# A change to a kernel

A Trainium2 kernel in raw Bass. Each change is traced through the code before it is run; then its result is given, and at the end why.

## The inputs

From the reference program:

~~~python
D_MODEL = 1024
BATCH = 1
SEQ = 512
DEPTH = 1
DEC_BATCH = 8
DEC_SEQ = 16
PAST_LEN = 512
CHUNK = 64
N_MEM = 256
EPS = 1e-6
GDN_HEADS = 4
GDN_DK = 128
GDN_DV = 128
GDN_CONV = 4
GDN_QK = GDN_HEADS * GDN_DK
GDN_V = GDN_HEADS * GDN_DV
GDN_CONV_DIM = 2 * GDN_QK + GDN_V
SC_DIM = 256
SC_GROUPS = 4
SC_CONV = 3
SB_HEADS = 4
SB_DH = 64
SB_W = SB_HEADS * SB_DH
SB_BLOCK = 128
D_MIX = GDN_V + SC_DIM + SB_W
IN_SIZES = (GDN_QK, GDN_QK, GDN_V, GDN_V, GDN_HEADS, GDN_HEADS,
            SC_DIM, SC_DIM, SC_DIM, SB_W, SB_W, SB_W)
D_IN = 2 * GDN_QK + 2 * GDN_V + 2 * GDN_HEADS + 3 * SC_DIM + 3 * SB_W
MEM_HEADS = 4
MEM_DH = 128
MEM_W = MEM_HEADS * MEM_DH
D_FF = 2816
FFN_CONV = 3
kernel_name = "hybrid_streaming_encoder_step"
F32 = jnp.float32
~~~

The reference program's inputs, by name, type and shape:

~~~text
x_prompt: float32 [1, 512, 1024]
x_sample: float32 [8, 16, 1024]
mem_prompt: float32 [1, 256, 1024]
state_gdn: float32 [1, 8, 4, 128, 128]
cache_gdn_conv: float32 [1, 8, 3, 1536]
cache_sc_conv: float32 [1, 8, 2, 256]
cache_sb_k: float32 [1, 8, 512, 4, 64]
cache_sb_v: float32 [1, 8, 512, 4, 64]
cache_mem_k: float32 [1, 8, 256, 4, 128]
cache_mem_v: float32 [1, 8, 256, 4, 128]
cache_ffn_conv: float32 [1, 8, 2, 2816]
norm_mix_g: float32 [1, 1024]
w_in: float32 [1, 1024, 3592]
gdn_conv_w: float32 [1, 4, 1536]
gdn_A_log: float32 [1, 4]
gdn_dt_bias: float32 [1, 4]
gdn_norm_g: float32 [1, 128]
sc_conv_w: float32 [1, 3, 256]
sc_norm_g: float32 [1, 256]
sb_norm_g: float32 [1, 256]
w_mix_out: float32 [1, 1024, 1024]
norm_mem_g: float32 [1, 1024]
mem_in_norm_g: float32 [1, 1024]
w_mq: float32 [1, 1024, 512]
w_mk: float32 [1, 1024, 512]
w_mv: float32 [1, 1024, 512]
mq_norm_g: float32 [1, 128]
mk_norm_g: float32 [1, 128]
w_mo: float32 [1, 512, 1024]
norm_ffn_g: float32 [1, 1024]
w_gate: float32 [1, 1024, 2816]
w_up: float32 [1, 1024, 2816]
ffn_conv_w: float32 [1, 3, 2816]
w_down: float32 [1, 2816, 1024]
~~~

## The kernel

This version passes the check below. Parts that the changes do not touch are left out, as marked.

~~~python
import concourse.bass as bass
from concourse import mybir
from contextlib import ExitStack
import math
F32 = mybir.dt.float32
F32R = mybir.dt.float32r
ALU = mybir.AluOpType
ACT = mybir.ActivationFunctionType
AX = mybir.AxisListType
P = 128
D_MODEL, SEQ, DEC_BATCH, DEC_SEQ, PAST_LEN = 1024, 512, 8, 16, 512
KD = D_MODEL // P
TOK = SEQ + DEC_BATCH * DEC_SEQ
PT = SEQ // P
NT = TOK // P
HALF = TOK // 2
N_MEM, EPS = 256, 1e-6
HEADS, DK = 4, 128
GDN_DIM = 3 * HEADS * DK
SC_DIM, SB_W, SB_DH = 256, 256, 64
D_IN = 3592
D_FF = 2816
FT = D_FF // P
GAB = 2048
SCOL = GAB + 2 * HEADS
CKCOL = SCOL + 3 * SC_DIM + SB_W
PAD = 3
RMAX = 60.0
RING = 6
BLK = 2048
LEVELS = 7
BLOCK = 64
LM_RING = 12
X_PARTS = 4
SAMPLE_LEVELS = 4
LANE_SIZES = (("w8", 64), ("cacheT", 288), ("cacheS", 32), ("gmk", 128), ("gcw", 48), ("scw", 6), ("gout", 8), ("gmq", 1),
              ("dtb", 4), ("alog", 4))
LANE_AT = {}
LANES = 0
for _name, _n in LANE_SIZES:
    LANE_AT[_name] = (LANES, _n)
    LANES += _n
SCRATCH = 1024
EARLY = 1152
ARENA = 16512
R0 = ARENA
R1 = R0 + NT * D_MODEL * 4
R2 = R1 + 2 * KD * TOK * 4
RF = R2 + 5 * BLK * 4
R3 = R2 + 6 * BLK * 4
CQ = R3 + 16 * TOK * 4
KT = CQ + 2 * TOK * 4
YB = KT + 2 * TOK * 4
TILE = 2048
DEEP = 4
# ... lines 56 to 62 stand in the diff
    ctx = ExitStack()
    with ctx:
        at_r5 = [R5]
        def at(name, shape, offset, dt=F32):
            return nc.alloc_sbuf_tensor_at(name, shape, dt, offset=offset)
        def keep(name, shape, dt=F32):
            n = 4
            for s in shape[1:]:
                n *= s
            t = at(name, shape, at_r5[0], dt)
            at_r5[0] += (n + 31) // 32 * 32
            return t
        def sem(name):
            return ctx.enter_context(nc.semaphore(name))
        def spread(ap, axis, shape):
            return ap.unsqueeze(axis).to_broadcast(shape)
        xres = at("xres", [P, NT, D_MODEL], R0)
        mhi = at("mhi", [P, KD, N_MEM], EARLY, F32R)
        memT = at("memT", [P, KD, N_MEM], RF)
        mlo = at("mlo", [P, KD, N_MEM], RF, F32R)
        scr = [at(f"scr{n}", [P, HEADS, P], R0 + 2048 * n) for n in range(10)]
        att_a = [at(f"att_a{n}", [P, 640], R0 + 5152 * n) for n in range(DEEP)]
        att_m = [at(f"att_m{n}", [P, 648], R0 + 5152 * n + 2560 if n < 3 else MEMV) for n in range(DEEP)]
        att_t = [t[:, 0:640] for t in att_m]
        hhi = at("hhi", [P, KD, TOK], R1, F32R)
        hlo = at("hlo", [P, KD, TOK], R1 + KD * TOK * 4, F32R)
        junk_mk = at("junk_mk", [P, HEADS, P], R3)
        SLOT = (EARLY, EARLY + 4096, EARLY + 8192, MEMV - 4096, RF, RF + 4096,
                R3 + 12 * TOK * 4, R3 + 12 * TOK * 4 + 4096)
        kTs = [at(f"kTs{n}", [P, 2, 512], SLOT[(0, 1, 4, 5)[n % 4]]) for n in range(DEC_BATCH)]
        vraw = [at(f"vraw{n}", [P, 4, 256], SLOT[(2, 3, 6, 7)[n % 4]]) for n in range(DEC_BATCH)]
        qbl = at("qbl", [P, 2, DEC_BATCH, 32], EARLY + 12288)
        ovs = [at(f"ovs{n}", [P, P], EARLY + 14336 + 512 * n) for n in range(2)]
        XT = [at(f"XT{n}", [P, HEADS, P], EARLY + TILE * n) for n in range(NT)]
        qkD = [at(f"qkD{n}", [P, HEADS, P], EARLY + TILE * (NT + n) if n < 2 else RF + TILE * (n - 2)) for n in range(NT)]
        LT = [at(f"LT{n}", [P, HEADS, P], R5 + TILE * n) for n in range(NT)]
        BT = TILE // 2
        XTb = [at(f"XTb{n}", [P, HEADS, BLOCK], R0 + TILE * (1, 1, 3, 3, 5)[n] + BT * (n % 2)) for n in range(NT)]
        Xb = [at(f"Xb{n}", [P, HEADS, BLOCK], MEMV - 4096 + BT * n if n < PT else R0 + TILE * 5 + BT) for n in range(NT)]
        lmb = [at(f"lmb{n}", [P, HEADS, BLOCK], MEMV + BT * n if n < PT else CQ + BT * (n - PT)) for n in range(LM_RING)]
        stS = at("stS", [P, DEC_BATCH, HEADS, P], R1 + 20480)
        stP = [at(f"stP{n}", [P, HEADS, P], R1 + 20480 + 16384 + 2048 * n) for n in range(2)]
        mkraw = [at(f"mkraw{n}", [P, 2, 512], R1 + 12288 + 4096 * n if n < 7 else EARLY) for n in range(DEC_BATCH)]
        kmT = [at(f"kmT{n}", [P, HEADS, N_MEM], EARLY + 4096 * n if n < 3 else R5 + 3328 + 4096 * (n - 3) if n < 5
                  else R1 + 4096 * (n - 5)) for n in range(DEC_BATCH)]
        vmask = [at(f"vmask{n}", [P, DEC_BATCH, P], R5 + 4096 * n) for n in range(2)]
        apart_q, apart_w = [at("apart_q", [P, 2, HEADS, P], R1), at("apart_w", [P, 2, HEADS, P], R1 + 2 * TILE)]
        smp_vn, smp_o = [at(f"smp{n}", [P, HEADS, P], R1 + TILE * (4 + n)) for n in range(2)]
        rsrc = [at(f"rsrc{n}", [P, HEADS, P], CQ + TILE * n) for n in range(2)]
        sqG = [at(f"sqG{n}", [P, TOK], CQ + TOK * 4 * n) for n in range(2)]
        rG = [at(f"rG{n}", [P, TOK], KT + TOK * 4 * n) for n in range(2)]
        mxhi = at("mxhi", [P, KD, TOK], R3 + 4 * TOK * 4, F32R)
        mxlo = at("mxlo", [P, KD, TOK], R1, F32R)
        sqA = [at(f"sqA{n}", [P, TOK], EARLY + 2560 * n if n < 4 else RF + 2560 * (n - 4) if n < 7 else SLOT[3]) for n in range(8)]
        sumrow = at("sumrow", [P, TOK], EARLY + 4 * 2560)
        qdiag = [at(f"qdiag{n}", [P, HEADS, P], EARLY + TILE * n) for n in range(2)]
        gT = at("gT", [P, TOK], YB)
        sqM = [at(f"sqM{n}", [P, TOK], R3 + 30720 + 2560 * n) for n in range(HEADS)]
        qrow = at("qrow", [P, TOK], R3 + 30720 + 2560 * HEADS)
        wraw = [at(f"wraw{n}", [P, BLK], R2 + BLK * 4 * n) for n in range(3)]
        wlo = [at(f"wlo{n}", [P, BLK], R2 + BLK * 4 * n, F32R) for n in range(3)]
        whi_gate = at("whi_gate", [P, BLK], EARLY + 4096, F32R)
        whi = [at(f"whi{n}", [P, BLK], R2 + BLK * 4 * (3 + n), F32R) for n in range(2)]
        qkvz = at("qkvz", [P, 16, TOK], R3)
        cq = at("cq", [P, 2, TOK], CQ)
        cq_odd = [at(f"cq_odd{n}", [P, SEQ], o) for n, o in enumerate((R0 + 18016, R3 + 38912))]
        yb = at("yb", [P, 2, TOK], YB)
        kT = at("kT", [P, 2, TOK], KT)
        xT = at("xT", [P, KD, TOK], R3)
        sqx = [at(f"sqx{n}", [P, 2, TOK], EARLY + 5120 * n) for n in range(3)]
        xhi = at("xhi", [P, KD, TOK], R0, F32R)
        xlo = at("xlo", [P, KD, TOK], R3 + KD * TOK * 4, F32R)
        SQX = (0, 1, 2, 1)
        mrow = [at(f"mrow{n}", [P, D_MODEL], CQ + 4096 * n) for n in range(2)]
        rx = at("rx", [P, TOK], YB)
        rcol = at("rcol", [P, NT], YB + TOK * 4)
        qm = at("qm", [P, HEADS, TOK], R3)
        omhi = at("omhi", [P, HEADS, TOK], R3 + 10240, F32R)
        omlo = at("omlo", [P, HEADS, TOK], R3 + 20480, F32R)
        gmem = at("gmem", [P, D_MODEL], R3 + 30720)
# ... lines 143 to 182 left out
        T_AT = {"gate": (R0, R0 + 6144), "up": (RF, at_ones)}
# ... lines 184 to 234 left out
        s = {n: sem(n) for n in (
# ... lines 236 to 244 left out
            "quarters", "s_raw", "s_hi", "s_lo", *[f"t{n}_{k}" for n in ("raw", "hi", "lo") for k in ("gate", "up")],
# ... lines 246 to 309 left out
        def gu_block(kind, j):
            return B_GU[j][1 if kind == "up" else 0]
        def seventh(kind, j):
            return j - SEVEN[kind][0] + 1
# ... lines 314 to 334 left out
        SEVEN_BLOCKS = {gu_block(kind, j): (kind, j) for kind in SEVEN for j in SEVEN[kind]}
# ... lines 336 to 362 left out
        def _(pe):
# ... lines 364 to 1073 left out
            across_half(("gate", 0), B_GU[0][0], 0)
            turn_norm3(4)
            across_half(("up", 0), B_GU[0][1], 0)
# ... lines 1077 to 1079 left out
            across_half(("gate", 0), B_GU[0][0], 1)
            across_half(("up", 0), B_GU[0][1], 1)
            def seven(kind, j):
# ... lines 1083 to 1100 left out
                first = kind == "gate" and seventh(kind, j) == 1
# ... lines 1102 to 1113 left out
                use[name, 1, 1] = use[name, 1, 0] if kind == "up" else use[name, "p5"]
                ends[i] = ("bank", (name, 1, 0))
            for j in range(1, FT // 2):
                for kind in ("gate", "up"):
                    if j in SEVEN[kind]:
# ... lines 1119 to 1259 left out
        def _(pool):
# ... lines 1261 to 1324 left out
            for l in range(LEVELS):
                up = lmask[:, l + 1, :] if l < LEVELS - 1 else uptri[:, :]
                link(G.tensor_tensor(lmask[:, l, :], up, lmask[:, l, :], ALU.subtract))
# ... lines 1328 to 1332 left out
                link(G.tensor_tensor(newi[:, 0:16], newi[:, 0:16], newi[:, 16 * q:16 * q + 16], ALU.add))
            link(G.tensor_copy(newm[0:64, 96:112], newi[0:64, 0:16]))
            link(G.tensor_copy(newm[64:P, 112:128], newi[64:P, 0:16]))
            G.tensor_scalar(newi[:, :], newm[:, :], -1.0, 1.0, ALU.mult, ALU.add).then_inc(s["consts"], 1)
            past = [n for n in range(NI) if not is_sample(n)]
            for n in past:
                evacuated(pool, ("z", n, 0))
                for t, v in ((att_a, 0.0), (att_m, 1.0)):
                    own = t[n % DEEP][:, 512:640]
                    ins = sel(out=own, in_=own, compare_op=ALU.is_ge, fill=v, base=-1, pattern=[[-1, P]], channel_multiplier=1)
                ins.then_inc(s["past_ready"], 1)
            def decays(i):
                pool.wait_ge(s["dt_ready"], i + 1)
                if i >= 2:
                    pool.wait_ge(s["lt_ready"], i - 1)
                G.tensor_tensor(scr[8 + i % 2][:, :, :], scr[4 + i % 2][:, :, :],
                                spread(tri(i)[:, :], 1, [P, HEADS, P]), ALU.mult).then_inc(s["dtu_ready"], 1)
            def level_mask(n):
                l, i = LM_ORDER[n]
                if n >= LM_RING:
                    filled(pool, ("Y",) + LM_ORDER[n - LM_RING])
                G.tensor_tensor(lmb[n % LM_RING][:, :, :], LTb[i][:, :, :], spread(lmask[:, l, upper], 1, [P, HEADS, BLOCK]),
                                ALU.mult).then_inc(s["lm_ready"], 1)
            filled(pool, ("z", NI - 1, 0))
            decays(0)
            for i in range(NT):
                if i + 1 < NT:
                    decays(i + 1)
                else:
                    filled(pool, ("grow", PT))
                    for n in range(PT, PT + 2):
                        level_mask(n)
                pool.wait_ge(s["lb_ready"], i + 1)
                link(G.tensor_tensor(XTb[i][:, :, :], LTb[i][:, :, :], spread(lmask[:, 0, upper], 1, [P, HEADS, BLOCK]), ALU.mult))
                G.tensor_tensor(XTb[i][:, :, :], spread(bident[:, :], 1, [P, HEADS, BLOCK]), XTb[i][:, :, :], ALU.subtract)\
                    .then_inc(s["xt0_ready"], 1)
                if i < PT:
                    level_mask(i)
            for n in range(PT + 2, len(LM_ORDER)):
                level_mask(n)
                if n == 15:
                    for j in range(NT):
                        ins = G.memset(XT[j][:, :, :], 0.0)
                    ins.then_inc(s["xt_zero"], 1)
            passed(pool, B_SB)
            G.memset(apart_w[:, :, :, :], 0.0)
            G.memset(apart_q[:, :, :, :], 0.0).then_inc(s["apart_zero"], 1)
            for i in B_OUT[0]:
                cut_lo(i)
            evacuated(pool, ("vn", PT))
            for h in range(HEADS):
                if h >= 2:
                    filled(pool, ("dSs", h - 2, 1))
                G.tensor_tensor(vmask[h % 2][:, :, :], spread(smp_vn[:, h, :], 1, [P, DEC_BATCH, P]),
                                spread(own8[:, :], 2, [P, DEC_BATCH, P]), ALU.mult).then_inc(s["vm_ready"], 1)
            for n, f in enumerate(GN):
                if n == 0:
                    filled(pool, ("oT", 0))
                pool.wait_ge(s["yhi_ready"], n + 1)
                G.tensor_tensor(mxlo[:, f, :], mixed(f), mxhi[:, f, :].bitcast(F32), ALU.subtract)\
                    .then_inc(s["ylo_ready"], 1)
            passed(pool, B_MV[1])
            for n in range(2):
                ins = G.memset(pz[n][:, :, :, :], 0.0)
            ins.then_inc(s["pz_ready"], 1)
            for n in range(3):
                for g in range(2):
                    evacuated(pool, ("norm3", n, g))
            for k in range(2):
                G.tensor_tensor(xq[0, k][:, :, :], quarter(hhi, 0, k).bitcast(F32), quarter(hlo, 0, k).bitcast(F32), ALU.add)\
                    .then_inc(s["quarters"], 1)
            def weight_sums(kind, j):
                i, t = gu_block(kind, j), traw[kind]
                pool.wait_ge(w_loaded[i % 3], 16 * (i // 3 + 1))
                passed(pool, gu_block(kind, j - 1))
                w = wv(wraw, i)
                G.tensor_tensor(t[:, 0], corner(w, 0, 1), corner(w, 0, 0), ALU.subtract)
                G.tensor_tensor(corner(w, 0, 1), corner(w, 1, 1), corner(w, 0, 1), ALU.subtract).then_inc(s["traw_" + kind], 1)
                pool.wait_ge(s["traw_" + kind], 2 * seventh(kind, j) - 1)
                link(G.tensor_tensor(t[:, 1], corner(w, 1, 1), t[:, 0], ALU.subtract))
# ... lines 1413 to 1419 stand in the diff
            V = nc.scalar.activation
            e = act_e
            chain = [0]
            def link(ins):
                chain[0] += 1
                ins.then_inc(s["act_chain"], 1)
                e.wait_ge(s["act_chain"], chain[0])
            def cut_hi(i):
                e.wait_ge(w_loaded[i % 3], 16 * (i // 3 + 1))
                if i == B_GU[0][0]:
                    filled(e, ("ms", PT, 1))
                elif i >= 2:
                    passed(e, i - 2)
                kind, j = SEVEN_BLOCKS.get(i, (None, 0))
                if kind:
                    e.wait_ge(s["traw_" + kind], 2 * seventh(kind, j) - 1)
                V(wv(whi, i), wv(wraw, i), ACT.Copy).then_inc(s["w_hi_ready"], 1)
                if kind:
                    e.wait_ge(s["traw_" + kind], 2 * seventh(kind, j))
                    V(thi[kind][:, :, :, :], traw[kind][:, :, :, :], ACT.Copy).then_inc(s["thi_" + kind], 1)
            def rstd(col, n=1, width=D_MODEL, sem="rstd_ready"):
                link(V(stat[:, 1, col:col + n], stat[:, 0, col:col + n], ACT.Ln, bias=epsc[:, :], scale=1.0 / width))
                V(stat[:, 2, col:col + n], stat[:, 1, col:col + n], ACT.Exp, scale=-0.5).then_inc(s[sem], 1)
            def hi_part(kind, n, dst):
                for g in range(2):
                    b = filled(e, (kind, n, g))
                    V(dst[:, :, half64(g)], eighths(b), ACT.Copy).then_inc(s["h_hi_ready"], 1)
            LN_EXP = "natural_log_exp_and_others"
            e.preload_act_table_set(LN_EXP)
            e.wait_ge(s["eps_ready"], 1)
            e.wait_ge(s["gains_loaded"], 16)
            def token_hi(p):
                e.wait_ge(s[f"x_loaded{p}"], 16)
                for k in (2 * p, 2 * p + 1):
                    V(xhi[:, k, :], xT[:, k, :], ACT.Copy, scale=gains[:, 0, k:k + 1]).then_inc(s["xhi_ready"], 1)
            def token_square(p):
                if p == 3:
                    e.wait_ge(s["sqs_ready"], 2)
                V(sqx[SQX[p]][:, :, :], xT[:, 2 * p:2 * p + 2, :], ACT.Square).then_inc(s["sqx_ready"], 1)
            token_hi(0)
            e.wait_ge(w_loaded[0], 16)
            V(whi[0][:, BLK // 2:BLK], wraw[0][:, BLK // 2:BLK], ACT.Copy).then_inc(s["w_hi_ready"], 1)
            token_square(0)
            token_hi(1)
            token_square(1)
            token_hi(2)
            token_hi(3)
            cut_hi(1)
            token_square(2)
            token_square(3)
            cut_hi(B_CQ)
            for h in range(2):
                b = filled(e, ("rx", h))
                ins = V(rx[:, h * HALF:(h + 1) * HALF], bank[b][:, 0:HALF], ACT.Ln, bias=epsc[:, :], scale=1.0 / D_MODEL)
                ins.then_inc(bank_free[b], 1)
            evacuated(e, ("rx", 1))
            V(rx[:, :], rx[:, :], ACT.Exp, scale=-0.5).then_inc(s["rx_ready"], 1)
            for k in range(KD):
                e.wait_ge(s["hf_ready"], k + 1)
                V(hhi[:, k, :], xT[:, k, :], ACT.Copy).then_inc(s["hhi_ready"], 1)
            b = filled(e, ("rcol", 0))
            V(rcol[:, :], bank[b][:, 0:8 * NT].rearrange("p (t e) -> p t e", e=8)[:, :, 0], ACT.Copy).then_inc(bank_free[b], 1)
            evacuated(e, ("rcol", 0))
            for t in range(NT):
                b = filled(e, ("ck", 0, t))
                V(ckv[:, t, :], bank[b][:, :], ACT.Copy, scale=rcol[:, t:t + 1]).then_inc(bank_free[b], 1)
            e.wait_ge(s["small_loaded"], 16)
            e.wait_ge(s["mrow_loaded"], 32)
            for n in range(2):
                ins = V(mrow[n][:, :], mrow[n][:, :], ACT.Square, accum_out=stat[:, 0, n:n + 1])
            link(ins)
            rstd(0, 2, sem="mk_rstd")
            def gate(ct):
                e.wait_ge(s["conv_done"], ct + 3)
                V(cb[ct % 2][:, PAD:PAD + TOK], qkvz[:, ct, :], ACT.Sigmoid).then_inc(s["sig_ready"], 1)
            def conv_half(ct, key, h):
                t = cb[ct % 2]
                b = filled(e, key)
                if h == 0:
                    V(t[:, PAD:PAD + HALF], bank[b][:, 0:HALF], ACT.Copy).then_inc(bank_free[b], 1)
# ... lines 1500 to 1574 left out
            for u, (name, i, c, h) in enumerate(UNITS):
# ... lines 1576 to 1600 left out
                if h == 1 and ct >= 1:
                    gate(ct - 1)
# ... lines 1603 to 1608 left out
            gate(11)
# ... lines 1610 to 1838 left out
            def act_hi(n):
# ... lines 1840 to 1842 left out
                elif n >= LEAD:
                    filled(e, (("up", FT // 2 - 1), 1, 1))
                else:
                    passed(e, gu_block("gate", SEVEN["gate"][-1]))
                evacuated(e, (("up", k // 2), k % 2, 0))
                evacuated(e, (("up", k // 2), k % 2, 1))
                V(act_slots(n)[0], act[:, k, :], ACT.Copy).then_inc(s["ahi_ready"], 1)
            def first_tap(ct):
                t, out, w = cb[ct % 2], act[:, ct, :], fcw[:, ct, 0:1]
                for h in range(2):
                    evacuated(e, (("gate", ct // 2), ct % 2, h))
# ... lines 1854 to 1862 left out
            for j in range(FT // 2):
                if j in SEVEN["gate"]:
                    first_copy("gate", j, v1)
# ... lines 1866 to 1868 left out
                if j > 0:
                    cut_hi(gu_block("up", j))
                for c in range(2):
                    ct = 2 * j + c
                    if j in SEVEN["gate"]:
# ... lines 1874 to 1877 left out
                    if ct == 0:
                        for c0 in range(2):
                            conv_half(c0, (("gate", 0), c0, 0), 0)
                        norm_hi("norm3", 4)
                        for c0 in range(2):
                            conv_half(c0, (("gate", 0), c0, 1), 1)
                    elif ct >= 2:
                        to_conv(ct, [(("gate", j), c, h) for h in range(2)])
                if j in SEVEN["up"]:
                    first_copy("up", j, u1)
# ... lines 1888 to 1895 left out
                if j == 0:
                    filled(e, (("gate", 0), 1, 1))
# ... lines 1898 to 1913 left out
        def _(dve):
# ... lines 1915 to 2417 left out
            def weight_sums(kind, j):
# ... lines 2419 to 2421 left out
                if kind == "gate" and seventh(kind, j) == 1:
# ... lines 2423 to 2447 left out
            def up_rest(j):
                name = ("up", j)
# ... lines 2450 to 2465 left out
            def gate_conv(ct):
                for h in range(2):
                    evacuated(dve, (("gate", ct // 2), ct % 2, h))
                taken = ct - 2 * SEVEN["gate"][0] + 1 if ct // 2 in SEVEN["gate"] else None
                conv(cb[ct % 2], act[:, ct, :], fcw[:, ct, :], 3, fcst[:, ct, :], 2, taken).then_inc(s["ffn_conv"], 1)
            def gate_rest(j):
                name = ("gate", j)
# ... lines 2473 to 2476 left out
                for c, h, t in ((0, 0, v1), (0, 1, v3), (1, 0, v2)):
                    b = filled(dve, (name, c, h))
                    to_conv(c, h, t, b).then_inc(bank_free[b], 1)
                    if (c, h) == (0, 1) and j in SEVEN["up"]:
                        weight_sums_lo("up", j)
                if j + 1 in SEVEN["gate"]:
                    weight_sums("gate", j + 1)
# ... lines 2484 to 2486 left out
            for j in range(FT // 2):
                if j in SEVEN["gate"]:
                    add_p6(("gate", j), v1, v2)
                if j > 0:
                    cut_lo(gu_block("up", j))
                if j in SEVEN["gate"]:
                    add_p7(("gate", j), v2, v3)
                if j in SEVEN["up"] and j not in SEVEN["gate"]:
                    weight_sums_lo("up", j)
                if j in SEVEN["gate"]:
                    gate_rest(j)
                else:
# ... lines 2499 to 2501 left out
                    if j + 1 in SEVEN["gate"]:
                        weight_sums("gate", j + 1)
                if j in SEVEN["up"]:
                    add_p6(("up", j), u1, u2)
                cut_lo(28 + 2 * j)
                if j in SEVEN["up"]:
                    add_p7(("up", j), u2, u3)
                if j + 1 in SEVEN["gate"]:
                    weight_sums_lo("gate", j + 1)
# ... lines 2511 to 2513 left out
                if j in SEVEN["up"]:
                    up_rest(j)
                else:
                    for c in range(2):
                        ct = 2 * j + c
                        dve.wait_ge(s["ffn_silu"], ct + 1)
                        for h in range(2):
                            b = filled(dve, (("up", j), c, h))
# ... lines 2522 to 2594 left out
~~~

## The check

Each version is built for the chip and then run in the instruction-level simulator with its race detector on. The run must end, and the outputs must be finite and agree with the reference within bounds. A version can fail by a data race, a semaphore race, a deadlock, NaN or inf, wrong values, a read of memory that it has not written, or a refusal by the build. The simulator fills memory that was never written with NaN and refuses most reads of bytes that still belong to an earlier tile. The race detector takes semaphore waits and drains, with what follows from them, as order. Queue order serves between TensorE's matmuls and transposes, except in the row-tile case below; on another engine it does not order a compute instruction's write after an earlier compute instruction's read, whatever the distance. It also counts as data races, when nothing orders them, two engines on one PSUM bank and 32-partition quadrant, reads included; two matmuls from different row tiles of one tiling mode into one bank and quadrant; and two Pool instructions in which different Q7 cores both read or both write the same 16 partitions, the cores being counted from each operand's start partition. A wait on an engine's compute instruction covers its earlier compute instructions. Most reads of SBUF or PSUM bytes last written under another tensor's name are refused, padding included.

## Change 1, to the kernel above

~~~diff
--- before.py
+++ after.py
@@ -56,7 +56,7 @@
 FIRST = 3
 WARM = 18
 LEAD = 2
-SEVEN = {"gate": range(2, 11), "up": range(1, 11)}
+SEVEN = {"gate": range(1, 11), "up": range(1, 11)}
 R5 = R3 + FT * TOK * 4
 MEMV = R5 + NT * 2048 + 2 * TOK * 4 + HEADS * N_MEM * 4
 def hybrid_step(nc, A, O):
@@ -1413,7 +1413,7 @@
                 G.tensor_tensor(t[:, 2], corner(w, 1, 0), t[:, 1], ALU.subtract).then_inc(s["traw_" + kind], 1)
             pool.wait_ge(s["s_raw"], 4)
             weight_sums("up", 1)
-            for j in SEVEN["gate"]:
+            for j in SEVEN["up"][1:]:
                 weight_sums("up", j)
         @block.scalar
         def _(act_e):
~~~

### Trace

1. Hunk 1 changes `SEVEN["gate"]` from 2..10 to 1..10. This touches `seventh("gate", j)`, `SEVEN_BLOCKS`, `first` on PE, the scalar and DVE branches for j = 1 (and `j + 1` at j = 0), `traw`/`thi` for gate at `R0` and `R0 + 6144`, and `traw_gate`/`thi_gate`. Hunk 2 changes Pool's tail loop from `SEVEN["gate"]` to `SEVEN["up"][1:]`.

2. Pool trips. `range(1, 11)[1:]` is `range(2, 11)`, so after `weight_sums("up", 1)` the trips are 2, 3, ..., 10. The old loop had the same trips. Without hunk 2, up 1 would run twice; with it, up runs once for each of ten blocks. For j = 1 the wait inside is `2 * 1 - 1 = 1`, for j = 5 it is 9, for j = 10 it is 19, and the increments total 20. Pool is unchanged.

3. Numbering for gate. `seventh` is now j - 1 + 1 = j: first trip 1, middle j = 5 gives 5, last j = 10 gives 10. Scalar `cut_hi` waits `traw_gate` at 1 and 2 for j = 1, 9 and 10 for j = 5, 19 and 20 for j = 10. The producer must run ten times. DVE calls `weight_sums("gate", j + 1)` when `j + 1 in SEVEN["gate"]`. At j = 0 the `else` branch makes the call for 1. At j = 1..9 `gate_rest` makes it for 2..10. At j = 10, 11 is outside the range. That is ten calls, so the totals agree.

4. Is the gate's low part made once per block? `weight_sums_lo("gate", j + 1)` follows `cut_lo(28 + 2 * j)` at j = 0..9, so blocks 1..10 each receive it once. For up 1, the old path was `j in SEVEN["up"] and j not in SEVEN["gate"]`. That is now false at j = 1, but `gate_rest(1)` reaches `(c, h) == (0, 1) and j in SEVEN["up"]` and makes the same call. One call remains, later in DVE order.

5. Can that later call close a cycle? It follows `filled(dve, (("gate", 1), 0, 1))`. That needs gate 1 on PE, not up 1. Gate 1 precedes up 1 in PE's loop `for kind in ("gate", "up")`. j = 2..10 have the same arrangement, so up 1 does not feed its own prerequisite here.

6. Conv counter: `taken = ct - 2 * SEVEN["gate"][0] + 1`. For ct = 2 it is 2 - 2 + 1 = 1, for ct = 3 it is 2, for ct = 21 it is 20. Before, ct = 4 gave 1. The base moves with the range. Scalar also enters its gate branch at j = 1 and calls `first_copy("gate", 1, v1)`, while DVE calls `add_p6` and `add_p7` on v1..v3. The two sides switch together.

7. Could scalar wait on DVE in a circle at j = 0? DVE's call for gate 1 comes in j = 0's gate part, after scalar's `conv_half` pieces. Scalar issues those in `ct == 0` before the later cuts. The up part of DVE, which waits `ffn_silu`, follows the sums. The printed order therefore shows no cycle. The extra wait under `if kind == "gate" and seventh(kind, j) == 1` is left out.

8. Are the gate sums at R0 early over live data? `traw["gate"]` at R0 lies over `xres`. The last printed PE transposes are `turn_norm3(4)`, issued before the halves 1 of gate 0. Gate 0's evacuated halves precede the j = 0 gate convs, so the transposes have completed. The placement of `xq` and the guard's wait in lines 2423-2447 are left out.

9. Does gate 1 see the activation sums ready? Formerly up 1 was the first seven-product block and came ahead of gate 2. Its wait could not depend on `first`, which names a gate block, since PE would then have used the sums before waiting. The wait in `seven` is in the omitted lines. Scalar's section after `filled(e, (("gate", 0), 1, 1))` runs in j = 0, ahead of its j = 1 work, and Pool's `s_raw` wait of 4 already precedes up 1.

10. Banks: `use[name, 1, 1]` takes `"p5"` for gate and `use[name, 1, 0]` for up, by kind, and the handover is keyed by name. Nothing printed ties it to block 2.

11. Weighing: every printed count shifts consistently. The riskiest new access is DVE's write of gate sums into R0 during j = 0, guarded by the `seventh(kind, j) == 1` condition, which moves to block 1 with the range. The remaining risk is that an omitted first-block wait now sits too early and closes a cycle with scalar's `cut_hi`. The forecast is a pass, with moderate confidence.

Verdict before the run: it passes the check (chance of passing: 60 in 100).

### Result

The version passed the check.

## Why change 1 passed

A near version failed with a data race:

~~~text
RaceCondition: Single-core race (core 0)
READ(traw_up_265) without proper synchronization with prior op WRITE(traw_up_265) which is Pool instruction #159, but this READ is only synchronized with Pool instructions through #157.
Prior Instruction I-7718 :  PL TensorTensor wait:S[bank_full7]>=33 out=[dt.float32@traw_up_265_set:[[1536, 128], [1, 512]]] in=[dt.float32@wraw2_182_set+128:[[2048, 128], [256, 4], [1, 128]], dt.float32@wraw2_182_set:[[2048, 128], [256, 4], [1, 128]]] op=AluOpType.subtract 
[cut]
~~~

From that version to this one:

~~~diff
--- before.py
+++ after.py
@@ -1414,5 +1414,5 @@
             pool.wait_ge(s["s_raw"], 4)
             weight_sums("up", 1)
-            for j in SEVEN["gate"]:
+            for j in SEVEN["up"][1:]:
                 weight_sums("up", j)
         @block.scalar
~~~

The easiest break was Pool's tail. `weight_sums("up", 1)` already runs on its own, so once gate starts at 1, looping over `SEVEN["gate"]` would repeat up 1. `for j in SEVEN["up"][1:]` gives 2..10: ten up blocks and 20 increments of `traw_up`.

The near version differs only in that loop line and so made eleven calls. In the repeat, the wait `2 * seventh(kind, j) - 1` is 1, already met by the first call. The blamed write, Pool #159, has the operands of `G.tensor_tensor(t[:, 0], corner(w, 0, 1), corner(w, 0, 0), ALU.subtract)`. The reader is not printed; it is likely the repeat's own `link(G.tensor_tensor(t[:, 1], corner(w, 1, 1), t[:, 0], ALU.subtract))`. No wait ahead of that read needed the repeat's increments, so order reached only #157. In the passing code each trip's odd threshold is new and covers that trip's `t[:, 0]` write. The rule is the check's: waits and drains count as order, and a wait on an engine's compute instruction covers its earlier compute instructions.

The gate side holds in the printed lines because its numbering is taken from `SEVEN["gate"][0]`: `seventh` and `taken` move together, and DVE's calls at j = 0..9 produce gate 1..10.

On a chip. No chip run of this version is shown, and a pass in the simulator leaves that open.

The trace in hindsight. The forecast was right. Step 2 decided it: trips 2..10, and up 1 would run twice without the loop edit. It did not carry the duplicate on to the met wait of 1 and the race. Recounted, steps 2, 3, 4 and 6 hold: 20 increments, ten gate calls, one low-part call for up 1, `taken` 1 to 20. Steps 7 to 9 rest partly on left-out lines or inference: the gate sums' guard, the cross-engine order at j = 0, and where PE waits. Step 11 counts that unseen guard as the closing line. The pass settles those doubts for the simulator only.

To carry over. When a range that also drives another engine's loop is widened, list that loop's trips with any call peeled off before it: a repeated trip finds its absolute semaphore threshold already met and loses its ordering.
